# A change to a kernel

A Trainium2 kernel in Tile. Each change is traced through the code before it is run; then its result is given, and at the end why.

## The inputs

From the reference program:

~~~python
D_MODEL = 1024
BATCH = 1
SEQ = 256
DEPTH = 1
D_MIX = D_MODEL
D_POOL = D_MIX // 2
D_ATTN = D_MIX - D_POOL
POOL_WINDOWS = (2, 4, 8, 16)
N_POOL_GROUPS = len(POOL_WINDOWS)
POOL_GROUP_DIM = D_POOL // N_POOL_GROUPS
HEAD_DIM = 64
N_HEADS = D_ATTN // HEAD_DIM
DILATION_PAIRS = ((128, 1), (512, 4), (2048, 16))
Q_BLOCK = 128
D_PROJ_IN = D_POOL + 3 * D_ATTN
D_FF = 2816
N_MOD = 9
EPS = 1e-6
DEPTH_2 = 2
N_MIXERS = 2
N_HEADS_2 = D_MODEL // HEAD_DIM
MIX_WIDTH = N_HEADS_2 * HEAD_DIM
N_KV_A = max(1, N_HEADS_2 // 8)
N_KV_B = max(1, N_HEADS_2 // 4)
WINDOW = 128
MOBA_BLOCK = 256
MOBA_TOPK = 3
MOBA_Q_CHUNK = 16
ROPE_THETA = 10000.0
NORM_EPS = 1e-5
NEG = -1e30
N_LAYERS_A = (DEPTH_2 + 1) // 2
N_LAYERS_B = DEPTH_2 // 2
IN_A = 2 * MIX_WIDTH + 2 * N_KV_A * HEAD_DIM
IN_B = 2 * MIX_WIDTH + 2 * N_KV_B * HEAD_DIM
_drawn_inputs = setup_inputs
def setup_inputs(seed=0):
    out = dict(first_inputs(seed))
    for name, value in second_inputs(seed + 1).items():
        if name != "x":
            out[name + "_2"] = value
    return out
def setup_inputs(seed=0):
    import zlib
    import numpy as np
    out = dict(_drawn_inputs(seed))
    spreads = {}
    factors = {'b_ada': 2.69,
     'g_ffn1': 7.367,
     'g_mix': 4.872,
     'pool_scale': 5.284,
     'g_ffn2': 7.279,
     'norm_g_2': 8.0,
     'sinks_a_2': 5.317,
     'final_g_2': 2.943}
    for name, (base, spread) in spreads.items():
        noise = np.random.default_rng([zlib.crc32(name.encode()), seed]).standard_normal(out[name].shape)
        drawn = base * np.exp(spread * noise) if base else spread * noise
        out[name] = jnp.asarray(drawn.astype(out[name].dtype))
    for name, factor in factors.items():
        out[name] = (out[name] * factor).astype(out[name].dtype)
    return out
~~~

## The kernel

This version passes the check below.

~~~python
from contextlib import ExitStack
import concourse.bass as bass
import concourse.tile as tile
from concourse import mybir
from concourse._compat import with_exitstack
F32 = mybir.dt.float32
F32R = mybir.dt.float32r
AF = mybir.ActivationFunctionType
OP = mybir.AluOpType
AX = mybir.AxisListType
S = 256
D = 1024
NCH = 11
@with_exitstack
def tile_two_blocks(ctx: ExitStack, tc: tile.TileContext, a, out: bass.AP):
    nc = tc.nc
    pe, act, dve, pool, sp = nc.tensor, nc.scalar, nc.vector, nc.gpsimd, nc.sync
    const = ctx.enter_context(tc.tile_pool(name="const", bufs=1))
    resid = ctx.enter_context(tc.tile_pool(name="resid", bufs=1))
    wraw = ctx.enter_context(tc.tile_pool(name="wraw", bufs=5))
    whi = ctx.enter_context(tc.tile_pool(name="whi", bufs=8))
    wlo = ctx.enter_context(tc.tile_pool(name="wlo", bufs=8))
    p4 = ctx.enter_context(tc.tile_pool(name="p4", bufs=12))
    p2 = ctx.enter_context(tc.tile_pool(name="p2", bufs=24))
    gtp = ctx.enter_context(tc.tile_pool(name="gtp", bufs=2))
    small = ctx.enter_context(tc.tile_pool(name="small", bufs=32))
    ps_mm = ctx.enter_context(tc.tile_pool(name="ps_mm", bufs=4, space=bass.MemoryType.PSUM))
    ps_tp = ctx.enter_context(tc.tile_pool(name="ps_tp", bufs=2, space=bass.MemoryType.PSUM))
    ps_sc = ctx.enter_context(tc.tile_pool(name="ps_sc", bufs=2, space=bass.MemoryType.PSUM))
    def b4(shape, dt=F32):
        return p4.tile(shape, dt, tag="b4", name="b4")
    def b2(shape, dt=F32):
        return p2.tile(shape, dt, tag="b2", name="b2")
    def sm(n):
        return small.tile([128, 16], F32, tag="sm", name="sm")[:, :n]
    def psum_mm():
        return ps_mm.tile([128, 512], F32, tag="mm", name="mm")
    def psum_tp():
        return ps_tp.tile([128, 4, 128], F32, tag="tp", name="tp")
    def psum_sc():
        return ps_sc.tile([128, 512], F32, tag="sc", name="sc")
    def cload(shape, src, name):
        t = const.tile(shape, F32, name=name)
        sp.dma_start(t, src)
        return t
    def row_bcast(src_row, n):
        return bass.AP(tensor=src_row.tensor, offset=src_row.offset, ap=[[0, 128], [1, n]])
    flip = [0]
    def evac(out, in_):
        flip[0] ^= 1
        if flip[0]:
            act.activation(out=out, in_=in_, func=AF.Copy)
        else:
            dve.tensor_copy(out, in_)
    def wload(src):
        raw = wraw.tile([128, 1024], F32, tag="raw", name="raw")
        sp.dma_start(raw, src)
        hi = whi.tile([128, 1024], F32R, tag="hi", name="hi")
        act.activation(out=hi, in_=raw, func=AF.Copy)
        lo = wlo.tile([128, 1024], F32R, tag="lo", name="lo")
        dve.tensor_tensor(out=lo, in0=raw, in1=hi.bitcast(F32), op=OP.subtract)
        return hi, lo
    def mm3(o, xh, xl, wh, wl, start, stop):
        pe.matmul(o, lhsT=xh, rhs=wh, start=start, stop=False)
        pe.matmul(o, lhsT=xh, rhs=wl, start=False, stop=False)
        pe.matmul(o, lhsT=xl, rhs=wh, start=False, stop=stop)
    h = [resid.tile([128, D], F32, name=f"h{t}") for t in range(2)]
    cT = cload([128, 8], a["c"], "cT")
    sp.dma_start(h[0], a["x"][0:128])
    sp.dma_start(h[1], a["x"][128:256])
    ident = cload([128, 128], a["ident"], "ident")
    bcol = cload([128, 3, 2, 8], a["b_col"], "bcol")
    gcol = cload([128, 5, 8], a["g_col"], "gcol")
    neg_half = const.tile([128, 1], F32, name="neg_half")
    pool.memset(neg_half, -0.5)
    ones = const.tile([128, 128], F32, name="ones")
    pool.memset(ones, 1.0)
    cs = const.tile([128, 8], F32, name="cs")
    act.activation(out=cs, in_=cT, func=AF.Silu)
    late = {}
    def load_late():
        late["rope"] = cload([128, 2, 3, 32], a["rope"], "rope")
        late["mask"] = cload([128, 2, 256], a["mask"], "mask")
        late["pscale"] = cload([128, 4], a["pool_scale"], "pscale")
        sk = const.tile([128, 16], F32, name="sinks")
        sp.dma_start(sk, row_bcast(a["sinks"], 16))
        late["sinks"] = sk
    def ada_units(chunk):
        acc = b4([128, 1024])
        for k in range(8):
            raw = wraw.tile([128, 1024], F32, tag="raw", name="raw")
            sp.dma_start(raw, a["w_ada"][chunk, k])
            if k == 0:
                dve.tensor_scalar(acc, raw, cs[:, 0:1], None, op0=OP.mult)
            else:
                dve.scalar_tensor_tensor(
                    out=acc, in0=raw, scalar=cs[:, k:k + 1], in1=acc, op0=OP.mult, op1=OP.add
                )
            if k < 7:
                yield None
        yield acc
    def ada_cols(acc):
        o = small.tile([128, 16], F32, tag="sm", name="sm")
        for hf in range(2):
            tp = psum_tp()
            for j in range(4):
                pe.transpose(tp[:, j, :], acc[:, hf * 512 + j * 128: hf * 512 + (j + 1) * 128], ident)
            dve.tensor_reduce(out=o[:, hf * 4:hf * 4 + 4], in_=tp, op=OP.add, axis=AX.X)
        return o[:, 0:8]
    A = [const.tile([128, 8], F32, name=f"A{i}") for i in range(3)]
    SH = [const.tile([128, 8], F32, name=f"SH{i}") for i in range(3)]
    GT = {}
    def fin_sh(i, acc):
        dve.tensor_tensor(out=SH[i], in0=ada_cols(acc), in1=bcol[:, i, 0], op=OP.add)
    def fin_sc(i, acc):
        t = sm(8)
        dve.tensor_tensor(out=t, in0=ada_cols(acc), in1=bcol[:, i, 1], op=OP.add)
        dve.scalar_tensor_tensor(out=A[i], in0=t, scalar=1.0, in1=gcol[:, i], op0=OP.add, op1=OP.mult)
    def fin_gt(i, acc):
        f = 1.0 if i == 1 else 0.5
        br = b4([128, 1024])
        sp.dma_start(br, row_bcast(a["b_ada"][3 * i + 2], 1024))
        g = gtp.tile([128, 1024], F32, tag="gt", name="gt")
        for hf in range(2):
            sl = slice(hf * 512, hf * 512 + 512)
            ps = psum_sc()
            pe.matmul(ps, lhsT=ones, rhs=acc[:, sl], start=True, stop=True)
            dve.tensor_tensor(out=g[:, sl], in0=br[:, sl], in1=ps, op=OP.add)
            if f != 1.0:
                dve.tensor_scalar(g[:, sl], g[:, sl], f, None, op0=OP.mult)
        GT[i] = g
    def ada_task(kind, i):
        chunk = 3 * i + {"sh": 0, "sc": 1, "gt": 2}[kind]
        for acc in ada_units(chunk):
            if acc is not None:
                {"sh": fin_sh, "sc": fin_sc, "gt": fin_gt}[kind](i, acc)
            yield
    def chain(*tasks):
        for k, i in tasks:
            yield from ada_task(k, i)
    def rms(ss0, ss1, eps):
        v = sm(1)
        dve.scalar_tensor_tensor(out=v, in0=ss0, scalar=eps, in1=ss1, op0=OP.add, op1=OP.add)
        r = sm(1)
        pool.tensor_tensor(out=r, in0=v, in1=neg_half, op=OP.pow)
        return r
    def sumsq(src, hf):
        junk = b2([128, 512])
        ss = sm(1)
        act.activation(out=junk, in_=src[:, hf * 512:hf * 512 + 512], func=AF.Square,
                       scale=1.0 / 32.0, accum_out=ss)
        return ss
    def split_T(src, scale=None, shift=None):
        tp = psum_tp()
        for j in range(4):
            pe.transpose(tp[:, j, :], src[:, j * 128:(j + 1) * 128], ident)
        hi = b2([128, 4, 128], F32R)
        lo = b2([128, 4, 128], F32R)
        if scale is None:
            act.activation(out=hi, in_=tp, func=AF.Copy)
            dve.tensor_tensor(out=lo, in0=tp, in1=hi.bitcast(F32), op=OP.subtract)
            return hi, lo
        n = b2([128, 4, 128])
        for j in range(4):
            if shift is None:
                dve.tensor_scalar(n[:, j], tp[:, j], scale[:, j:j + 1], None, op0=OP.mult)
            else:
                dve.tensor_scalar(n[:, j], tp[:, j], scale[:, j:j + 1], shift[:, j:j + 1],
                                  op0=OP.mult, op1=OP.add)
        act.activation(out=hi, in_=n, func=AF.Copy)
        dve.tensor_tensor(out=lo, in0=n, in1=hi.bitcast(F32), op=OP.subtract)
        return hi, lo
    def norm_T(src, rstd, scale, shift):
        res = []
        for hf in range(2):
            xh = b2([128, 512])
            dve.tensor_scalar(xh, src[:, hf * 512:hf * 512 + 512], rstd, None, op0=OP.mult)
            res.append(split_T(xh, scale[:, hf * 4:hf * 4 + 4],
                               None if shift is None else shift[:, hf * 4:hf * 4 + 4]))
        return res
    def proj(nT, units, n):
        ps = psum_mm()
        kpu = 1024 // n
        for k in range(8):
            hi, lo = units[k // kpu]
            hi = hi.rearrange("p (k n) -> p k n", n=n)[:, k % kpu]
            lo = lo.rearrange("p (k n) -> p k n", n=n)[:, k % kpu]
            xh, xl = nT[k // 4]
            mm3(ps[:, :n], xh[:, k % 4], xl[:, k % 4], hi, lo, k == 0, k == 7)
        return ps[:, :n]
    def down(w, xT, nk, defer, epilogue, step=None):
        acc = [[psum_mm() for _ in range(2)] for _ in range(2)]
        def go(t, k, u):
            xh, xl = xT(t, k)
            hi, lo = u
            for x, w_, st, sp_ in ((xh, hi, k == 0, False), (xh, lo, False, False),
                                   (xl, hi, False, k == nk - 1)):
                for hf in range(2):
                    pe.matmul(acc[t][hf], lhsT=x, rhs=w_[:, hf * 512:hf * 512 + 512],
                              start=st, stop=sp_)
        for k in range(nk - defer):
            u = wload(w[k])
            for t in range(2):
                go(t, k, u)
            if step is not None:
                step(k)
        us = [wload(w[k]) for k in range(nk - defer, nk)]
        for t in range(2):
            for k in range(nk - defer, nk):
                go(t, k, us[k - nk + defer])
            epilogue(t, acc[t])
    def residual(t, acc, gate):
        ss = []
        for hf in range(2):
            sl = slice(hf * 512, hf * 512 + 512)
            if gate is not None:
                tmp = b2([128, 512])
                dve.tensor_tensor(out=tmp, in0=gate[:, sl], in1=acc[hf], op=OP.mult)
                dve.tensor_tensor(out=h[t][:, sl], in0=h[t][:, sl], in1=tmp, op=OP.add)
            else:
                dve.tensor_tensor(out=h[t][:, sl], in0=h[t][:, sl], in1=acc[hf], op=OP.add)
            ss.append(sumsq(h[t], hf))
        return ss
    def ffn(nT, wgu, wdn, epilogue, side, per_chunk):
        hT = []
        for c in range(NCH):
            us = [wload(wgu[c, u]) for u in range(4)]
            hc = (b2([128, 2, 256], F32R), b2([128, 2, 256], F32R)) if False else b4([128, 2, 2, 256], F32R)
            hT.append(hc)
            for t in range(2):
                ps = proj(nT[t], us, 512)
                s = small_row.tile([128, 256], F32, tag="silu", name="silu")
                act.activation(out=s, in_=ps[:, 0:256], func=AF.Silu)
                f = small_row.tile([128, 256], F32, tag="ff", name="ff")
                dve.tensor_tensor(out=f, in0=s, in1=ps[:, 256:512], op=OP.mult)
                tp = psum_tp()
                for j in range(2):
                    pe.transpose(tp[:, j, :], f[:, j * 128:(j + 1) * 128], ident)
                sl = slice(t * 128, t * 128 + 128)
                act.activation(out=hc[:, 0, :, sl], in_=tp[:, 0:2], func=AF.Copy)
                dve.tensor_tensor(out=hc[:, 1, :, sl], in0=tp[:, 0:2],
                                  in1=hc[:, 0, :, sl].bitcast(F32), op=OP.subtract)
            for _ in range(per_chunk):
                next(side, None)
        def xT(t, k):
            sl = slice(t * 128, t * 128 + 128)
            return hT[k // 2][:, 0, k % 2, sl], hT[k // 2][:, 1, k % 2, sl]
        for _ in side:
            pass
        down(wdn, xT, 22, 6, epilogue)
    small_row = ctx.enter_context(tc.tile_pool(name="small_row", bufs=2))
    def rope_apply(ps, nh, t):
        n = nh * 64
        cos = late["rope"][:, t, 0].unsqueeze(1).unsqueeze(1).to_broadcast([128, nh, 2, 32])
        v = ps.rearrange("p (h e i) -> p h e i", h=nh, e=2)
        t1 = b2([128, 512])[:, :n].rearrange("p (h e i) -> p h e i", h=nh, e=2)
        t2 = b2([128, 512])[:, :n].rearrange("p (h e i) -> p h e i", h=nh, e=2)
        dve.tensor_tensor(out=t1, in0=v, in1=cos, op=OP.mult)
        for e in range(2):
            sn = late["rope"][:, t, 1 + e].unsqueeze(1).to_broadcast([128, nh, 32])
            dve.tensor_tensor(out=t2[:, :, e], in0=v[:, :, 1 - e], in1=sn, op=OP.mult)
        dve.tensor_tensor(out=t1, in0=t1, in1=t2, op=OP.add)
        return t1.rearrange("p h e i -> p (h e i)")
    def q_prep(ps, t, rope):
        src = rope_apply(ps, 8, t) if rope else ps
        v = src.rearrange("p (h d) -> p h d", h=8)
        hl = b4([128, 8, 2, 64], F32R)
        act.activation(out=hl[:, :, 0], in_=v, func=AF.Copy)
        dve.tensor_tensor(out=hl[:, :, 1], in0=v, in1=hl[:, :, 0].bitcast(F32), op=OP.subtract)
        qT = b4([128, 8, 128], F32R)
        for g in range(2):
            tp = psum_tp()
            for j in range(4):
                pe.transpose(tp[:, j, :],
                             hl[:, g * 4 + j].rearrange("p a d -> p (a d)").bitcast(F32), ident)
            evac(qT[:, g * 4:g * 4 + 4], tp)
        return qT
    def k_prep(ps, nk, t, rope, kT):
        src = rope_apply(ps, nk, t) if rope else ps
        v = src.rearrange("p (h d) -> p h d", h=nk)
        for g in range((nk + 3) // 4):
            m = min(4, nk)
            vb = v[:, g * 4:g * 4 + m].unsqueeze(2).to_broadcast([128, m, 2, 64])
            kh = b2([128, 4, 2, 64], F32R)[:, :m]
            kl = b2([128, 4, 2, 64], F32R)[:, :m]
            act.activation(out=kh, in_=vb, func=AF.Copy)
            dve.tensor_tensor(out=kl, in0=vb, in1=kh.bitcast(F32), op=OP.subtract)
            for part, kk in enumerate((kh, kl)):
                tp = psum_tp()
                for j in range(m):
                    pe.transpose(tp[:, j, :], kk[:, j].rearrange("p a d -> p (a d)").bitcast(F32), ident)
                evac(kT[g][part][:, :m, t * 128:t * 128 + 128], tp[:, :m])
    def attn_batch(kind, t, qT, h0, i0, nh, grp, kT, v, o):
        nk = 128 * (t + 1)
        nb = t + 1
        ps = psum_sc().rearrange("p (h k) -> p h k", k=nk)
        for i in range(nh):
            kv = (h0 + i0 + i) // grp
            for part in range(2):
                pe.matmul(ps[:, i], lhsT=qT[:, i0 + i], rhs=kT[kv // 4][part][:, kv % 4, 0:nk],
                          start=part == 0, stop=part == 1)
        s = b2([128, 512]).rearrange("p (h k) -> p h k", k=nk)
        if kind == "dil":
            bias = late["dil"][(h0 + i0) // 4][:, (h0 + i0) % 4:(h0 + i0) % 4 + nh, 256 - nk:]
        else:
            bias = late["mask"][:, 0 if kind == "slide" else 1, 256 - nk:].unsqueeze(1).to_broadcast(
                [128, nh, nk])
        dve.tensor_tensor(out=s, in0=ps, in1=bias, op=OP.add)
        mx = sm(nh)
        dve.tensor_reduce(out=mx, in_=s, op=OP.max, axis=AX.X)
        nm = sm(nh)
        sk = late["sinks"][:, h0 + i0:h0 + i0 + nh]
        if kind == "slide":
            dve.scalar_tensor_tensor(out=mx, in0=mx, scalar=0.125, in1=sk, op0=OP.mult, op1=OP.max)
            dve.tensor_scalar(nm, mx, -1.0, None, op0=OP.mult)
        else:
            dve.tensor_scalar(nm, mx, -0.125, None, op0=OP.mult)
        den = sm(nh)
        for i in range(nh):
            act.activation(out=s[:, i], in_=s[:, i], func=AF.Exp, bias=nm[:, i:i + 1], scale=0.125,
                           accum_out=den[:, i:i + 1])
        if kind == "slide":
            es = sm(nh)
            dve.tensor_tensor(out=es, in0=sk, in1=nm, op=OP.add)
            act.activation(out=es, in_=es, func=AF.Exp)
            dve.tensor_tensor(out=den, in0=den, in1=es, op=OP.add)
        rd = sm(nh)
        dve.reciprocal(out=rd, in_=den)
        tp = psum_tp()
        for i in range(nh):
            for b in range(nb):
                pe.transpose(tp[:, i * nb + b, :], s[:, i, b * 128:(b + 1) * 128], ident)
        pT = b2([128, 4, 128])
        evac(pT, tp)
        po = psum_sc()[:, :nh * 64].rearrange("p (h d) -> p h d", d=64)
        for i in range(nh):
            kv = (h0 + i0 + i) // grp
            for b in range(nb):
                pe.matmul(po[:, i], lhsT=pT[:, i * nb + b], rhs=v[b][:, kv * 64:kv * 64 + 64],
                          start=b == 0, stop=b == nb - 1)
        dve.tensor_tensor(out=o[:, i0:i0 + nh], in0=po,
                          in1=rd.unsqueeze(2).to_broadcast([128, nh, 64]), op=OP.mult)
    def attn(kind, t, qT, h0, grp, kT, v):
        o = b2([128, 8, 64])
        nh = 4 // (t + 1)
        for i0 in range(0, 8, nh):
            attn_batch(kind, t, qT, h0, i0, nh, grp, kT, v, o)
        return o
    def mixer(nT, epilogue, side):
        load_late()
        late["dil"] = []
        kT = [(b4([128, 4, 256], F32R), b4([128, 4, 256], F32R)) for _ in range(2)]
        qT, v, u = [None, None], [None, None], [None, None]
        def chunk(c):
            us = [wload(a["w_in"][c, i]) for i in range(4)]
            for t in range(2):
                yield t, proj(nT[t], us, 512)
                next(side, None)
        for t, ps in chunk(0):
            k_prep(ps, 8, t, False, kT)
        for t, ps in chunk(1):
            qT[t] = q_prep(ps, t, False)
        for g in range(2):
            d = b4([128, 4, 256])
            sp.dma_start(d, a["dil"][g])
            late["dil"].append(d)
        for t, ps in chunk(2):
            v[t] = b2([128, 512])
            evac(v[t], ps)
        o = [attn("dil", t, qT[t], 0, 1, kT, v) for t in range(2)]
        for t, ps in chunk(3):
            u[t] = b2([128, 512])
            evac(u[t], ps)
        wp = b2([128, 4, 128])
        sp.dma_start(wp, a["w_pool"])
        pm = [b4([128, 4, 256]), b2([128, 4, 128])]
        sp.dma_start(pm[0], a["pm0"])
        sp.dma_start(pm[1], a["pm1"])
        yT = b4([128, 4, 256])
        yh = b4([128, 4, 256], F32R)
        yl = b4([128, 4, 256], F32R)
        for g in range(4):
            ps = psum_sc()[:, 0:256]
            pe.matmul(ps, lhsT=u[0][:, g * 128:(g + 1) * 128], rhs=pm[0][:, g], start=True, stop=False)
            pe.matmul(ps[:, 128:], lhsT=u[1][:, g * 128:(g + 1) * 128], rhs=pm[1][:, g],
                      start=False, stop=True)
            pooled = b2([128, 256])
            evac(pooled, ps)
            ps2 = psum_sc()[:, 0:256]
            pe.matmul(ps2, lhsT=wp[:, g], rhs=pooled, start=True, stop=True)
            dve.tensor_scalar(yT[:, g], ps2, late["pscale"][:, g:g + 1], None, op0=OP.mult)
        act.activation(out=yh, in_=yT, func=AF.Copy)
        dve.tensor_tensor(out=yl, in0=yT, in1=yh.bitcast(F32), op=OP.subtract)
        oT = [split_T(o[t].rearrange("p h d -> p (h d)")) for t in range(2)]
        def xT(t, k):
            if k < 4:
                sl = slice(t * 128, t * 128 + 128)
                return yh[:, k, sl], yl[:, k, sl]
            return oT[t][0][:, k - 4], oT[t][1][:, k - 4]
        for _ in side:
            pass
        down(a["w_out"], xT, 8, 6, epilogue)
    def layer(kind, nT, win, nkv, wout, epilogue):
        grp = 16 // nkv
        kT = [(b4([128, 4, 256], F32R), b4([128, 4, 256], F32R))]
        v = [None, None]
        qT = {}
        oT = {}
        def chunk(c, n):
            us = [wload(win[c][i]) for i in range(n * 8 // 1024)]
            for t in range(2):
                yield t, proj(nT[t], us, n)
        for t, ps in chunk(0, nkv * 128):
            k_prep(ps[:, :nkv * 64], nkv, t, True, kT)
            v[t] = b2([128, 512])
            evac(v[t][:, :nkv * 64], ps[:, nkv * 64:])
        for c in range(2):
            for t, ps in chunk(1 + c, 512):
                qT[c, t] = q_prep(ps, t, True)
        o = {}
        gz = {}
        def zc(c):
            for t, ps in chunk(3 + c, 512):
                e = b2([128, 512])
                act.activation(out=e, in_=ps, func=AF.Exp, scale=-1.0)
                dve.tensor_scalar(e, e, 1.0, None, op0=OP.add)
                dve.reciprocal(out=e, in_=e)
                dve.tensor_tensor(out=e, in0=e, in1=ps, op=OP.mult)
                gz[c, t] = e
        def heads(c):
            for t in range(2):
                o[c, t] = attn(kind, t, qT[c, t], 8 * c, grp, kT, v)
        heads(0)
        zc(0)
        heads(1)
        zc(1)
        for t in range(2):
            for c in range(2):
                ov = o[c, t].rearrange("p h d -> p (h d)")
                dve.tensor_tensor(out=ov, in0=ov, in1=gz[c, t], op=OP.mult)
                oT[c, t] = split_T(ov)
        def xT(t, k):
            hi, lo = oT[k // 4, t]
            return hi[:, k % 4], lo[:, k % 4]
        down(wout, xT, 8, 6, epilogue)
    side0 = chain(("sc", 0), ("sh", 0))
    for _ in side0:
        pass
    nT = {}
    for t in range(2):
        ss = [sumsq(h[t], hf) for hf in range(2)]
        nT[t] = norm_T(h[t], rms(ss[0], ss[1], 1e-6), A[0], SH[0])
    def mod_epilogue(i):
        def ep(t, acc):
            ss = residual(t, acc, GT[i])
            if i < 2:
                nT[t] = norm_T(h[t], rms(ss[0], ss[1], 1e-6), A[i + 1], SH[i + 1])
            else:
                r = rms(ss[0], ss[1], 1e-6)
                for hf in range(2):
                    sl = slice(hf * 512, hf * 512 + 512)
                    dve.scalar_tensor_tensor(out=h[t][:, sl], in0=h[t][:, sl], scalar=r,
                                             in1=late["gfin"][:, sl], op0=OP.mult, op1=OP.mult)
                s2 = [sumsq(h[t], hf) for hf in range(2)]
                nT[t] = norm_T(h[t], rms(s2[0], s2[1], 1e-5), gcol[:, 3], None)
        return ep
    ffn(dict(nT), a["w1_gu"], a["w1_down"], mod_epilogue(0),
        chain(("gt", 0), ("sc", 1), ("sh", 1), ("gt", 1)), 3)
    mixer(dict(nT), mod_epilogue(1), chain(("sc", 2), ("sh", 2)))
    late["gfin"] = gtp.tile([128, 1024], F32, tag="gt", name="gfin")
    sp.dma_start(late["gfin"], row_bcast(a["g_final"], 1024))
    ffn(dict(nT), a["w2_gu"], a["w2_down"], mod_epilogue(2), chain(("gt", 2)), 1)
    def ep_a(t, acc):
        ss = residual(t, acc, None)
        nT[t] = norm_T(h[t], rms(ss[0], ss[1], 1e-5), gcol[:, 4], None)
    layer("slide", dict(nT), a["w_in_a"], 2, a["w_out2"][0], ep_a)
    fg = gtp.tile([128, 1024], F32, tag="gt", name="fg")
    sp.dma_start(fg, row_bcast(a["final_g"], 1024))
    def ep_b(t, acc):
        ss = residual(t, acc, None)
        r = rms(ss[0], ss[1], 1e-5)
        for hf in range(2):
            sl = slice(hf * 512, hf * 512 + 512)
            o = b2([128, 512])
            dve.scalar_tensor_tensor(out=o, in0=h[t][:, sl], scalar=r, in1=fg[:, sl],
                                     op0=OP.mult, op1=OP.mult)
            sp.dma_start(out[t * 128:t * 128 + 128, sl], o)
    layer("moba", dict(nT), a["w_in_b"], 4, a["w_out2"][1], ep_b)
def _layouts(i):
    import numpy as np
    def C(x):
        return np.ascontiguousarray(x)
    def units(w):
        n = w.shape[1]
        r = 1024 // n
        return C(w.reshape(8 // r, r, 128, n).transpose(0, 2, 1, 3).reshape(8 // r, 128, 1024))
    def gate_up(g, u):
        g = g.reshape(4, 2, 128, NCH, 256)
        u = u.reshape(4, 2, 128, NCH, 256)
        w = np.stack([g, u], axis=4)
        return C(w.transpose(3, 0, 2, 1, 4, 5).reshape(NCH, 4, 128, 1024))
    d = {}
    d["x"] = C(i["x"].reshape(256, 1024))
    d["c"] = C(i["c"].reshape(8, 128).T)
    d["w_ada"] = C(i["w_ada"].reshape(8, 128, 9, 1024).transpose(2, 0, 1, 3))
    b = i["b_ada"].reshape(9, 1024)
    d["b_ada"] = C(b)
    d["b_col"] = C(b.reshape(3, 3, 8, 128)[:, 0:2].transpose(3, 0, 1, 2))
    g = np.stack([i["g_ffn1"].reshape(-1), i["g_mix"].reshape(-1), i["g_ffn2"].reshape(-1),
                  i["norm_g_2"][0], i["norm_g_2"][1]])
    d["g_col"] = C(g.reshape(5, 8, 128).transpose(2, 0, 1))
    d["w1_gu"] = gate_up(i["w1_gate"][0], i["w1_up"][0])
    d["w1_down"] = C(i["w1_down"].reshape(22, 128, 1024))
    d["w2_gu"] = gate_up(i["w2_gate"][0], i["w2_up"][0])
    d["w2_down"] = C(i["w2_down"].reshape(22, 128, 1024))
    w = i["w_in"][0]
    d["w_in"] = C(np.stack([units(w[:, o:o + 512]) for o in (1024, 512, 1536, 0)]))
    d["w_pool"] = C(i["w_pool"][0].transpose(1, 0, 2))
    d["pool_scale"] = C(i["pool_scale"].reshape(4, 128).T)
    d["w_out"] = C(i["w_out"].reshape(8, 128, 1024))
    w = i["w_in_a_2"][0]
    d["w_in_a0"] = units(w[:, 1024:1280])
    d["w_in_a1"] = C(np.stack([units(w[:, o:o + 512]) for o in (0, 512, 1280, 1792)]))
    w = i["w_in_b_2"][0]
    d["w_in_b0"] = units(w[:, 1024:1536])
    d["w_in_b1"] = C(np.stack([units(w[:, o:o + 512]) for o in (0, 512, 1536, 2048)]))
    d["w_out2"] = C(i["w_out_2"].reshape(2, 8, 128, 1024))
    d["sinks"] = C(i["sinks_a_2"].reshape(1, 16))
    d["g_final"] = C(i["g_final"].reshape(1, 1024))
    d["final_g"] = C(i["final_g_2"].reshape(1, 1024))
    return d
def _constants():
    import numpy as np
    f = np.float32
    d = {"ident": np.eye(128, dtype=f)}
    pos = np.arange(256, dtype=f)
    inv = np.power(f(10000.0), -np.arange(0, 64, 2, dtype=f) / f(64)).astype(f)
    ang = pos[:, None] * inv[None, :]
    cos, sin = np.cos(ang).astype(f), np.sin(ang).astype(f)
    r = np.stack([cos, -sin, sin], axis=1).reshape(2, 128, 3, 32)
    d["rope"] = np.ascontiguousarray(r.transpose(1, 0, 2, 3))
    q = np.arange(128)[:, None] + 128
    s = np.arange(256)[None, :]
    delta = q - s
    m = np.zeros((128, 2, 256), f)
    m[:, 0][(delta < 0) | (delta >= 128)] = -1e30
    m[:, 1][delta < 0] = -1e30
    d["mask"] = m
    mult = (delta <= 128).astype(np.int64) + (delta % 4 == 0) + (delta % 16 == 0)
    ok = (delta >= 0) & (mult > 0)
    lm = np.log(np.maximum(mult, 1).astype(np.float64))
    dil = np.full((8, 128, 256), -1e30, f)
    for hd in range(8):
        slope = 2.0 ** (-(hd + 1))
        dil[hd][ok] = (8.0 * (lm - slope * delta))[ok].astype(f)
    d["dil"] = np.ascontiguousarray(dil.reshape(2, 4, 128, 256).transpose(0, 2, 1, 3))
    pm = np.zeros((4, 256, 256), np.float64)
    for g, w in enumerate((2, 4, 8, 16)):
        for t in range(256):
            lo = max(0, t - w + 1)
            pm[g, lo:t + 1, t] = 1.0 / min(t + 1, w)
            pm[g, t, t] -= 1.0
    pm = pm.astype(f)
    d["pm0"] = np.ascontiguousarray(pm[:, :128, :].transpose(1, 0, 2))
    d["pm1"] = np.ascontiguousarray(pm[:, 128:, 128:].transpose(1, 0, 2))
    return d
def kernel(**inputs):
    import numpy as _np
    import concourse.bacc as _bacc
    import concourse.tile as _tile
    from concourse import mybir as _mybir
    from concourse.bass_utils import run_bass_kernel_spmd as _run
    arrays = _layouts({k: _np.asarray(v) for k, v in inputs.items()})
    arrays.update(_constants())
    nc = _bacc.Bacc("TRN2", target_bir_lowering=False, num_devices=1)
    ap = {}
    for k, v in arrays.items():
        ap[k] = nc.dram_tensor(f"in_{k}_dram", v.shape, _mybir.dt.from_np(v.dtype), kind="ExternalInput").ap()
    for n in "ab":
        a0, a1 = ap[f"w_in_{n}0"], ap[f"w_in_{n}1"]
        ap[f"w_in_{n}"] = [a0] + [a1[j] for j in range(4)]
    out = nc.dram_tensor("out_0_dram", (1, 256, 1024), _mybir.dt.float32, kind="ExternalOutput").ap()
    with _tile.TileContext(nc) as tc:
        tile_two_blocks(tc, ap, out[0])
    r = _run(nc, [{f"in_{k}_dram": v for k, v in arrays.items()}], core_ids=[0])
    return r.results[0]["out_0_dram"]
~~~

## The check

Each version is built for the chip and then run in the instruction-level simulator with its race detector on. The run must end, and the outputs must be finite and agree with the reference within bounds. A version can fail by a data race, a semaphore race, a deadlock, NaN or inf, wrong values, a read of memory that it has not written, or a refusal by the build. The simulator fills memory that was never written with NaN and refuses most reads of bytes that still belong to an earlier tile. Tile gives a tile its slot at its first write; tiles of one tag take their slots in the order in which the code first writes them, while other ready work may be reordered; a deadlock over slots is found when the kernel is built.

## Change 1, to the kernel above

~~~diff
--- before.py
+++ after.py
@@ -21,7 +21,7 @@
     whi = ctx.enter_context(tc.tile_pool(name="whi", bufs=8))
     wlo = ctx.enter_context(tc.tile_pool(name="wlo", bufs=8))
     p4 = ctx.enter_context(tc.tile_pool(name="p4", bufs=12))
-    p2 = ctx.enter_context(tc.tile_pool(name="p2", bufs=24))
+    p2 = ctx.enter_context(tc.tile_pool(name="p2", bufs=23))
     gtp = ctx.enter_context(tc.tile_pool(name="gtp", bufs=2))
     small = ctx.enter_context(tc.tile_pool(name="small", bufs=32))
     ps_mm = ctx.enter_context(tc.tile_pool(name="ps_mm", bufs=4, space=bass.MemoryType.PSUM))
@@ -77,14 +77,23 @@
     pool.memset(ones, 1.0)
     cs = const.tile([128, 8], F32, name="cs")
     act.activation(out=cs, in_=cT, func=AF.Silu)
+    cs32 = const.tile([128, 8, 32], F32, name="cs32")
+    dve.tensor_copy(cs32, cs.unsqueeze(2).to_broadcast([128, 8, 32]))
+    sel = const.tile([128, 1], F32, name="sel")
+    pool.memset(sel, 0.0)
+    for g in range(4):
+        pool.memset(sel[32 * g:32 * g + 1], 1.0)
+    identR = const.tile([128, 128], F32R, name="identR")
+    dve.tensor_copy(identR, ident)
     late = {}
     def load_late():
-        late["rope"] = cload([128, 2, 3, 32], a["rope"], "rope")
+        late["rope"] = cload([128, 2, 2, 3, 32], a["rope"], "rope")
         late["mask"] = cload([128, 2, 256], a["mask"], "mask")
         late["pscale"] = cload([128, 4], a["pool_scale"], "pscale")
         sk = const.tile([128, 16], F32, name="sinks")
         sp.dma_start(sk, row_bcast(a["sinks"], 16))
-        late["sinks"] = sk
+        dve.tensor_scalar(sk, sk, -1.0, None, op0=OP.mult)
+        late["nsinks"] = sk
     def ada_units(chunk):
         acc = b4([128, 1024])
         for k in range(8):
@@ -177,7 +186,7 @@
             dve.tensor_scalar(xh, src[:, hf * 512:hf * 512 + 512], rstd, None, op0=OP.mult)
             res.append(split_T(xh, scale[:, hf * 4:hf * 4 + 4],
                                None if shift is None else shift[:, hf * 4:hf * 4 + 4]))
-        return res
+        return lambda k: (res[k // 4][0][:, k % 4], res[k // 4][1][:, k % 4])
     def proj(nT, units, n):
         ps = psum_mm()
         kpu = 1024 // n
@@ -185,8 +194,8 @@
             hi, lo = units[k // kpu]
             hi = hi.rearrange("p (k n) -> p k n", n=n)[:, k % kpu]
             lo = lo.rearrange("p (k n) -> p k n", n=n)[:, k % kpu]
-            xh, xl = nT[k // 4]
-            mm3(ps[:, :n], xh[:, k % 4], xl[:, k % 4], hi, lo, k == 0, k == 7)
+            xh, xl = nT(k)
+            mm3(ps[:, :n], xh, xl, hi, lo, k == 0, k == 7)
         return ps[:, :n]
     def down(w, xT, nk, defer, epilogue, step=None):
         acc = [[psum_mm() for _ in range(2)] for _ in range(2)]
@@ -221,25 +230,86 @@
                 dve.tensor_tensor(out=h[t][:, sl], in0=h[t][:, sl], in1=acc[hf], op=OP.add)
             ss.append(sumsq(h[t], hf))
         return ss
-    def ffn(nT, wgu, wdn, epilogue, side, per_chunk):
+    def swiglu(ps, hc, t):
+        s = small_row.tile([128, 256], F32, tag="silu", name="silu")
+        act.activation(out=s, in_=ps[:, 0:256], func=AF.Silu)
+        f = small_row.tile([128, 256], F32, tag="ff", name="ff")
+        dve.tensor_tensor(out=f, in0=s, in1=ps[:, 256:512], op=OP.mult)
+        tp = psum_tp()
+        for j in range(2):
+            pe.transpose(tp[:, j, :], f[:, j * 128:(j + 1) * 128], ident)
+        sl = slice(t * 128, t * 128 + 128)
+        act.activation(out=hc[:, 0, :, sl], in_=tp[:, 0:2], func=AF.Copy)
+        dve.tensor_tensor(out=hc[:, 1, :, sl], in0=tp[:, 0:2],
+                          in1=hc[:, 0, :, sl].bitcast(F32), op=OP.subtract)
+    def new_hc():
+        return b4([128, 2, 2, 256], F32R)
+    def start():
+        xT = [b2([128, 2, 256]) for _ in range(4)]
+        for t in range(2):
+            ss = [sumsq(h[t], hf) for hf in range(2)]
+            r = rms(ss[0], ss[1], 1e-6)
+            for hf in range(2):
+                xh = b2([128, 512])
+                dve.tensor_scalar(xh, h[t][:, hf * 512:hf * 512 + 512], r, None, op0=OP.mult)
+                tp = psum_tp()
+                for j in range(4):
+                    pe.transpose(tp[:, j, :], xh[:, j * 128:(j + 1) * 128], ident)
+                for q in range(2):
+                    act.activation(out=xT[hf * 2 + q][:, :, t * 128:t * 128 + 128],
+                                   in_=tp[:, 2 * q:2 * q + 2], func=AF.Copy)
+        nh = [b2([128, 2, 256], F32R) for _ in range(4)]
+        nl = [b2([128, 2, 256], F32R) for _ in range(4)]
+        acc = [[psum_mm() for _ in range(2)], [psum_mm() for _ in range(2)], [psum_sc() for _ in range(2)]]
+        wc = None
+        for k in range(8):
+            pa = psum_tp().rearrange("p a b -> p (a b)")
+            for u in range(2):
+                raw = wraw.tile([128, 1024], F32, tag="raw", name="raw")
+                sp.dma_start(raw, a["w_ada1"][k, u])
+                for j in range(4):
+                    pe.matmul(pa[32 * j:32 * j + 32, 0:256], lhsT=cs32[:, u * 4 + j],
+                              rhs=raw[:, j * 256:j * 256 + 256], start=u == 0, stop=u == 1)
+            row = small_row.tile([128, 256], F32, tag="silu", name="row")
+            act.activation(out=row, in_=pa[:, 0:256], func=AF.Copy)
+            pc = psum_tp().rearrange("p a b -> p (a b)")
+            for j in range(2):
+                pe.matmul(pc[:, j:j + 1], lhsT=row[:, j * 128:j * 128 + 128], rhs=sel, start=True, stop=True)
+            dve.scalar_tensor_tensor(out=A[0][:, k:k + 1], in0=pc[:, 0:1], scalar=b1[:, k:k + 1],
+                                     in1=gcol[:, 0, k:k + 1], op0=OP.add, op1=OP.mult)
+            dve.tensor_tensor(out=SH[0][:, k:k + 1], in0=pc[:, 1:2], in1=bcol[:, 0, 0, k:k + 1], op=OP.add)
+            n = small_row.tile([128, 256], F32, tag="ff", name="n")
+            dve.tensor_scalar(n, xT[k // 2][:, k % 2], A[0][:, k:k + 1], SH[0][:, k:k + 1],
+                              op0=OP.mult, op1=OP.add)
+            xh, xl = nh[k // 2][:, k % 2], nl[k // 2][:, k % 2]
+            act.activation(out=xh, in_=n, func=AF.Copy)
+            dve.tensor_tensor(out=xl, in0=n, in1=xh.bitcast(F32), op=OP.subtract)
+            wab = wload(a["w1_start"][k])
+            if k % 2 == 0:
+                wc = wload(a["w1_gu"][2, k // 2])
+            for c in range(3):
+                hi, lo = [x[:, c * 512:c * 512 + 512] for x in wab] if c < 2 else \
+                    [x[:, (k % 2) * 512:(k % 2) * 512 + 512] for x in wc]
+                for t in range(2):
+                    sl = slice(t * 128, t * 128 + 128)
+                    mm3(acc[c][t], xh[:, sl], xl[:, sl], hi, lo, k == 0, k == 7)
         hT = []
-        for c in range(NCH):
+        for c in range(3):
+            hT.append(new_hc())
+            for t in range(2):
+                swiglu(acc[c][t], hT[c], t)
+        def view(t):
+            sl = slice(t * 128, t * 128 + 128)
+            return lambda k: (nh[k // 2][:, k % 2, sl], nl[k // 2][:, k % 2, sl])
+        return [view(0), view(1)], hT
+    def ffn(nT, wgu, wdn, epilogue, side, per_chunk, hT=()):
+        hT = list(hT)
+        for c in range(len(hT), NCH):
             us = [wload(wgu[c, u]) for u in range(4)]
-            hc = (b2([128, 2, 256], F32R), b2([128, 2, 256], F32R)) if False else b4([128, 2, 2, 256], F32R)
+            hc = new_hc()
             hT.append(hc)
             for t in range(2):
-                ps = proj(nT[t], us, 512)
-                s = small_row.tile([128, 256], F32, tag="silu", name="silu")
-                act.activation(out=s, in_=ps[:, 0:256], func=AF.Silu)
-                f = small_row.tile([128, 256], F32, tag="ff", name="ff")
-                dve.tensor_tensor(out=f, in0=s, in1=ps[:, 256:512], op=OP.mult)
-                tp = psum_tp()
-                for j in range(2):
-                    pe.transpose(tp[:, j, :], f[:, j * 128:(j + 1) * 128], ident)
-                sl = slice(t * 128, t * 128 + 128)
-                act.activation(out=hc[:, 0, :, sl], in_=tp[:, 0:2], func=AF.Copy)
-                dve.tensor_tensor(out=hc[:, 1, :, sl], in0=tp[:, 0:2],
-                                  in1=hc[:, 0, :, sl].bitcast(F32), op=OP.subtract)
+                swiglu(proj(nT[t], us, 512), hc, t)
             for _ in range(per_chunk):
                 next(side, None)
         def xT(t, k):
@@ -249,34 +319,39 @@
             pass
         down(wdn, xT, 22, 6, epilogue)
     small_row = ctx.enter_context(tc.tile_pool(name="small_row", bufs=2))
-    def rope_apply(ps, nh, t):
+    def rope_apply(ps, nh, t, w):
         n = nh * 64
-        cos = late["rope"][:, t, 0].unsqueeze(1).unsqueeze(1).to_broadcast([128, nh, 2, 32])
+        cos = late["rope"][:, w, t, 0].unsqueeze(1).unsqueeze(1).to_broadcast([128, nh, 2, 32])
         v = ps.rearrange("p (h e i) -> p h e i", h=nh, e=2)
         t1 = b2([128, 512])[:, :n].rearrange("p (h e i) -> p h e i", h=nh, e=2)
         t2 = b2([128, 512])[:, :n].rearrange("p (h e i) -> p h e i", h=nh, e=2)
         dve.tensor_tensor(out=t1, in0=v, in1=cos, op=OP.mult)
         for e in range(2):
-            sn = late["rope"][:, t, 1 + e].unsqueeze(1).to_broadcast([128, nh, 32])
+            sn = late["rope"][:, w, t, 1 + e].unsqueeze(1).to_broadcast([128, nh, 32])
             dve.tensor_tensor(out=t2[:, :, e], in0=v[:, :, 1 - e], in1=sn, op=OP.mult)
         dve.tensor_tensor(out=t1, in0=t1, in1=t2, op=OP.add)
         return t1.rearrange("p h e i -> p (h e i)")
     def q_prep(ps, t, rope):
-        src = rope_apply(ps, 8, t) if rope else ps
+        src = rope_apply(ps, 8, t, 0) if rope else ps
         v = src.rearrange("p (h d) -> p h d", h=8)
         hl = b4([128, 8, 2, 64], F32R)
-        act.activation(out=hl[:, :, 0], in_=v, func=AF.Copy)
-        dve.tensor_tensor(out=hl[:, :, 1], in0=v, in1=hl[:, :, 0].bitcast(F32), op=OP.subtract)
+        if rope:
+            act.activation(out=hl[:, :, 0], in_=v, func=AF.Copy)
+            dve.tensor_tensor(out=hl[:, :, 1], in0=v, in1=hl[:, :, 0].bitcast(F32), op=OP.subtract)
+        else:
+            act.activation(out=hl[:, :, 0], in_=v, func=AF.Copy, scale=-0.125)
+            dve.scalar_tensor_tensor(out=hl[:, :, 1], in0=v, scalar=-0.125,
+                                     in1=hl[:, :, 0].bitcast(F32), op0=OP.mult, op1=OP.subtract)
         qT = b4([128, 8, 128], F32R)
         for g in range(2):
             tp = psum_tp()
             for j in range(4):
-                pe.transpose(tp[:, j, :],
-                             hl[:, g * 4 + j].rearrange("p a d -> p (a d)").bitcast(F32), ident)
+                pe.transpose(tp.bitcast(F32R)[:, j, :],
+                             hl[:, g * 4 + j].rearrange("p a d -> p (a d)"), identR)
             evac(qT[:, g * 4:g * 4 + 4], tp)
         return qT
     def k_prep(ps, nk, t, rope, kT):
-        src = rope_apply(ps, nk, t) if rope else ps
+        src = rope_apply(ps, nk, t, 1) if rope else ps
         v = src.rearrange("p (h d) -> p h d", h=nk)
         for g in range((nk + 3) // 4):
             m = min(4, nk)
@@ -288,40 +363,39 @@
             for part, kk in enumerate((kh, kl)):
                 tp = psum_tp()
                 for j in range(m):
-                    pe.transpose(tp[:, j, :], kk[:, j].rearrange("p a d -> p (a d)").bitcast(F32), ident)
+                    pe.transpose(tp.bitcast(F32R)[:, j, :], kk[:, j].rearrange("p a d -> p (a d)"), identR)
                 evac(kT[g][part][:, :m, t * 128:t * 128 + 128], tp[:, :m])
     def attn_batch(kind, t, qT, h0, i0, nh, grp, kT, v, o):
         nk = 128 * (t + 1)
         nb = t + 1
-        ps = psum_sc().rearrange("p (h k) -> p h k", k=nk)
+        s = b2([128, 512]).rearrange("p (h k) -> p h k", k=nk)
+        nm = sm(nh)
+        den = sm(nh)
+        nsk = late["nsinks"][:, h0 + i0:h0 + i0 + nh]
+        for i1 in range(0, nh, 2):
+            ps = psum_sc().rearrange("p (h k) -> p h k", k=256)
+            for i in range(2):
+                hd = h0 + i0 + i1 + i
+                kv = hd // grp
+                for part in range(2):
+                    pe.matmul(ps[:, i], lhsT=qT[:, i0 + i1 + i], rhs=kT[kv // 4][part][:, kv % 4],
+                              start=part == 0, stop=part == 1)
+            for i in range(i1, i1 + 2):
+                hd = h0 + i0 + i
+                if kind == "dil":
+                    bias = late["dil"][hd // 4][:, hd % 4, 256 - nk:]
+                else:
+                    bias = late["mask"][:, 0 if kind == "slide" else 1, 256 - nk:]
+                dve.tensor_tensor_reduce(
+                    out=s[:, i], in0=ps[:, i - i1, 0:nk], in1=bias, scale=1.0,
+                    scalar=nsk[:, i:i + 1] if kind == "slide" else 3e38,
+                    op0=OP.add, op1=OP.min, accum_out=nm[:, i:i + 1])
         for i in range(nh):
-            kv = (h0 + i0 + i) // grp
-            for part in range(2):
-                pe.matmul(ps[:, i], lhsT=qT[:, i0 + i], rhs=kT[kv // 4][part][:, kv % 4, 0:nk],
-                          start=part == 0, stop=part == 1)
-        s = b2([128, 512]).rearrange("p (h k) -> p h k", k=nk)
-        if kind == "dil":
-            bias = late["dil"][(h0 + i0) // 4][:, (h0 + i0) % 4:(h0 + i0) % 4 + nh, 256 - nk:]
-        else:
-            bias = late["mask"][:, 0 if kind == "slide" else 1, 256 - nk:].unsqueeze(1).to_broadcast(
-                [128, nh, nk])
-        dve.tensor_tensor(out=s, in0=ps, in1=bias, op=OP.add)
-        mx = sm(nh)
-        dve.tensor_reduce(out=mx, in_=s, op=OP.max, axis=AX.X)
-        nm = sm(nh)
-        sk = late["sinks"][:, h0 + i0:h0 + i0 + nh]
-        if kind == "slide":
-            dve.scalar_tensor_tensor(out=mx, in0=mx, scalar=0.125, in1=sk, op0=OP.mult, op1=OP.max)
-            dve.tensor_scalar(nm, mx, -1.0, None, op0=OP.mult)
-        else:
-            dve.tensor_scalar(nm, mx, -0.125, None, op0=OP.mult)
-        den = sm(nh)
-        for i in range(nh):
-            act.activation(out=s[:, i], in_=s[:, i], func=AF.Exp, bias=nm[:, i:i + 1], scale=0.125,
+            act.activation(out=s[:, i], in_=s[:, i], func=AF.Exp, bias=nm[:, i:i + 1], scale=-1.0,
                            accum_out=den[:, i:i + 1])
         if kind == "slide":
             es = sm(nh)
-            dve.tensor_tensor(out=es, in0=sk, in1=nm, op=OP.add)
+            dve.tensor_tensor(out=es, in0=nm, in1=nsk, op=OP.subtract)
             act.activation(out=es, in_=es, func=AF.Exp)
             dve.tensor_tensor(out=den, in0=den, in1=es, op=OP.add)
         rd = sm(nh)
@@ -332,7 +406,7 @@
                 pe.transpose(tp[:, i * nb + b, :], s[:, i, b * 128:(b + 1) * 128], ident)
         pT = b2([128, 4, 128])
         evac(pT, tp)
-        po = psum_sc()[:, :nh * 64].rearrange("p (h d) -> p h d", d=64)
+        po = psum_mm()[:, :nh * 64].rearrange("p (h d) -> p h d", d=64)
         for i in range(nh):
             kv = (h0 + i0 + i) // grp
             for b in range(nb):
@@ -422,10 +496,8 @@
         def zc(c):
             for t, ps in chunk(3 + c, 512):
                 e = b2([128, 512])
-                act.activation(out=e, in_=ps, func=AF.Exp, scale=-1.0)
-                dve.tensor_scalar(e, e, 1.0, None, op0=OP.add)
-                dve.reciprocal(out=e, in_=e)
-                dve.tensor_tensor(out=e, in0=e, in1=ps, op=OP.mult)
+                act.activation(out=e, in_=ps, func=AF.Tanh, scale=0.5)
+                dve.scalar_tensor_tensor(out=e, in0=e, scalar=1.0, in1=ps, op0=OP.add, op1=OP.mult)
                 gz[c, t] = e
         def heads(c):
             for t in range(2):
@@ -437,19 +509,16 @@
         for t in range(2):
             for c in range(2):
                 ov = o[c, t].rearrange("p h d -> p (h d)")
-                dve.tensor_tensor(out=ov, in0=ov, in1=gz[c, t], op=OP.mult)
+                dve.scalar_tensor_tensor(out=ov, in0=ov, scalar=0.5, in1=gz[c, t], op0=OP.mult, op1=OP.mult)
                 oT[c, t] = split_T(ov)
         def xT(t, k):
             hi, lo = oT[k // 4, t]
             return hi[:, k % 4], lo[:, k % 4]
         down(wout, xT, 8, 6, epilogue)
-    side0 = chain(("sc", 0), ("sh", 0))
-    for _ in side0:
-        pass
+    b1 = const.tile([128, 8], F32, name="b1")
+    dve.tensor_scalar(b1, bcol[:, 0, 1], 1.0, None, op0=OP.add)
+    n0, h0 = start()
     nT = {}
-    for t in range(2):
-        ss = [sumsq(h[t], hf) for hf in range(2)]
-        nT[t] = norm_T(h[t], rms(ss[0], ss[1], 1e-6), A[0], SH[0])
     def mod_epilogue(i):
         def ep(t, acc):
             ss = residual(t, acc, GT[i])
@@ -464,8 +533,8 @@
                 s2 = [sumsq(h[t], hf) for hf in range(2)]
                 nT[t] = norm_T(h[t], rms(s2[0], s2[1], 1e-5), gcol[:, 3], None)
         return ep
-    ffn(dict(nT), a["w1_gu"], a["w1_down"], mod_epilogue(0),
-        chain(("gt", 0), ("sc", 1), ("sh", 1), ("gt", 1)), 3)
+    ffn(n0, a["w1_gu"], a["w1_down"], mod_epilogue(0),
+        chain(("gt", 0), ("sc", 1), ("sh", 1), ("gt", 1)), 4, h0)
     mixer(dict(nT), mod_epilogue(1), chain(("sc", 2), ("sh", 2)))
     late["gfin"] = gtp.tile([128, 1024], F32, tag="gt", name="gfin")
     sp.dma_start(late["gfin"], row_bcast(a["g_final"], 1024))
@@ -503,6 +572,8 @@
     d["x"] = C(i["x"].reshape(256, 1024))
     d["c"] = C(i["c"].reshape(8, 128).T)
     d["w_ada"] = C(i["w_ada"].reshape(8, 128, 9, 1024).transpose(2, 0, 1, 3))
+    w = i["w_ada"].reshape(2, 4, 128, 9, 8, 128)[:, :, :, (1, 0)]
+    d["w_ada1"] = C(w.transpose(4, 0, 2, 1, 3, 5).reshape(8, 2, 128, 1024))
     b = i["b_ada"].reshape(9, 1024)
     d["b_ada"] = C(b)
     d["b_col"] = C(b.reshape(3, 3, 8, 128)[:, 0:2].transpose(3, 0, 1, 2))
@@ -510,6 +581,8 @@
                   i["norm_g_2"][0], i["norm_g_2"][1]])
     d["g_col"] = C(g.reshape(5, 8, 128).transpose(2, 0, 1))
     d["w1_gu"] = gate_up(i["w1_gate"][0], i["w1_up"][0])
+    g = np.concatenate([d["w1_gu"][c].reshape(4, 128, 2, 512).transpose(0, 2, 1, 3) for c in range(2)], axis=3)
+    d["w1_start"] = C(g.reshape(8, 128, 1024))
     d["w1_down"] = C(i["w1_down"].reshape(22, 128, 1024))
     d["w2_gu"] = gate_up(i["w2_gate"][0], i["w2_up"][0])
     d["w2_down"] = C(i["w2_down"].reshape(22, 128, 1024))
@@ -537,22 +610,22 @@
     inv = np.power(f(10000.0), -np.arange(0, 64, 2, dtype=f) / f(64)).astype(f)
     ang = pos[:, None] * inv[None, :]
     cos, sin = np.cos(ang).astype(f), np.sin(ang).astype(f)
-    r = np.stack([cos, -sin, sin], axis=1).reshape(2, 128, 3, 32)
-    d["rope"] = np.ascontiguousarray(r.transpose(1, 0, 2, 3))
+    r = np.stack([cos, -sin, sin], axis=1).reshape(2, 128, 3, 32).transpose(1, 0, 2, 3)
+    d["rope"] = np.ascontiguousarray(np.stack([r * f(-0.125), r], axis=1))
     q = np.arange(128)[:, None] + 128
     s = np.arange(256)[None, :]
     delta = q - s
     m = np.zeros((128, 2, 256), f)
-    m[:, 0][(delta < 0) | (delta >= 128)] = -1e30
-    m[:, 1][delta < 0] = -1e30
+    m[:, 0][(delta < 0) | (delta >= 128)] = 1e30
+    m[:, 1][delta < 0] = 1e30
     d["mask"] = m
     mult = (delta <= 128).astype(np.int64) + (delta % 4 == 0) + (delta % 16 == 0)
     ok = (delta >= 0) & (mult > 0)
     lm = np.log(np.maximum(mult, 1).astype(np.float64))
-    dil = np.full((8, 128, 256), -1e30, f)
+    dil = np.full((8, 128, 256), 1e30, f)
     for hd in range(8):
         slope = 2.0 ** (-(hd + 1))
-        dil[hd][ok] = (8.0 * (lm - slope * delta))[ok].astype(f)
+        dil[hd][ok] = (slope * delta - lm)[ok].astype(f)
     d["dil"] = np.ascontiguousarray(dil.reshape(2, 4, 128, 256).transpose(0, 2, 1, 3))
     pm = np.zeros((4, 256, 256), np.float64)
     for g, w in enumerate((2, 4, 8, 16)):
~~~

### Trace

**1. Hunks in order.**
- `p2` goes from 24 to 23 buffers.
- New constants `cs32`, `sel`, `identR`. `rope` grows to [128,2,2,3,32]. `sinks` is negated in place and renamed `nsinks`.
- `norm_T` returns a lambda, and `proj` calls it.
- New `swiglu`, `new_hc`, `start`. `ffn` accepts three ready `hT` chunks.
- `rope_apply` takes an index `w`. `q_prep` scales q by -0.125. q/k transposes move to F32R.
- `attn_batch` scores heads in pairs over 256 columns, uses `tensor_tensor_reduce` with min, and `po` moves to `psum_mm`.
- The gate uses Tanh. `b1` is added. The first ffn takes 4 side steps per chunk.
- Host layouts: `w_ada1`, `w1_start`, `rope`, positive masks, negated `dil`.

**2. Space in bytes per partition.** `resid` 8192, `wraw` 20480, `whi`+`wlo` 65536, `p4` 49152, `p2` 23×2048 = 47104, `gtp` 8192, `small` 2048, `small_row` 2×2×1024 = 4096. The sum is 204800. Constants padded to 32 bytes: 32+512+192+160+32+512+32 = 1472, then `cs32` 1024, `sel` 32, `identR` 512, `rope` 1536, `mask` 2048, `pscale` 32, `sinks` 64, A and SH 192, `b1` 32. These come to 6944. The total is 211744. The Trainium skill's SBUF page gives about 208 KiB usable, which is 212992. It fits by a little over 1,000 bytes. PSUM stays at 4+2+2 = 8 banks.

**3. Does `p2` with 23 slots still suffice?** In `start`: `xT` 4, `nh` 4, `nl` 4, plus `junk` and `xh`. In `layer` at `heads(1)`: nT 8, v 2, o 4, gz 2, plus `s` and `pT`, giving 18. At the split: o 4, gz 4, oT 8 give 16. In the epilogue: old oT 8 beside new nT 8 and two temporaries per half, under 23. No hold cycle follows.

**4. `p4` in the first ffn, 12 slots.** One `ada_task` has 8 yields, so four tasks need 32 steps. Loop c = 3..10 gives 8×4 = 32, where the old loop gave 33. The last `fin_gt` runs at step 32 in c = 10: `hT` 11 + `acc` 1, and `br` would be a thirteenth. Is that a deadlock? Both `pe.matmul(ps, lhsT=ones, rhs=acc[:, sl]...)` need only `acc` and the two `sc` slots, not `br`. They finish, `acc` is released, and `br` takes its slot. `acc` is first written at step 25 (c = 9), before `hc` of c = 10, and then 12 are held. The cycle does not form.

**5. PSUM in `start`.** `acc` holds 4 `mm` and 2 `sc` slots. Each k takes `pa` then `pc` from the two `tp` slots. `pa` is released by the row copy and `pc` by the two dve reads. None of these readers waits on `acc`. Nothing else asks for `mm` or `sc` until `swiglu` reads `acc`. `small_row` is entered and `b1` assigned before `start()` is called, so the closures resolve.

**6. `pa` accumulation.** For u = 0, j = 0..3, the matmul writes `pa[32*j:32*j+32, 0:256]` with `start`. For u = 1 it adds. Can the start for j = 1 clear the bits for j = 0? The PSUM page of the Trainium skill says the zero region is bank × written quadrants, and each j owns one full quadrant, so no. The lhsT is [128,32] and K is 128 throughout, so no two row tiles write one bank. Output starts 0/32/64/96 are legal column positions. All 128 partitions are written before `row` copies them.

**7. `pc`.** `sel` is zero, then one at partitions 0, 32, 64, 96, so the product sums the four quadrants' rows. Are uninitialised bytes multiplied? `row` and `sel` are fully written. The second `start=True` clears bits but not the data in column 0. Only columns 0 and 1 are read.

**8. `w_ada1` layout.** Axes (u, j, p, chunk, k, 128) with `(1, 0)` put scale first. The transpose gives (k, u, p, j, 2, 128), so `raw[:, j*256:...]` is scale then shift for input row (4u+j)·128+p, matching `cs32[:, u*4+j]`. `pc[:, 0:1]` is scale: (sc + b + 1)·g with `b1`. `pc[:, 1:2]` is shift with `bcol[:, 0, 0]`. Both equal the old formulas.

**9. `xT` and `w1_start`.** `xT[hf*2+q]` receives tp blocks 2q and 2q+1, which are feature blocks 4hf+2q+{0,1}, so block k is `[k // 2][:, k % 2]`. k = 0, 5, 7 give tiles 0, 2, 3. `w1_start[k]` joins chunks 0 and 1, 512 columns each. Chunk 2 uses unit k//2, half k%2, and `wc` from even k stays live for odd k. `mm3` starts at k = 0 and stops at k = 7, each group in its own bank.

**10. Signs of attention.** q carries -0.125 (w = 0 of `rope`, or the Copy scale), k uses w = 1. `s` = -logit + positive mask, and `dil` = slope·delta - lm is minus an eighth of the old table. min(s) = -max, so exp(-s + nm) is right. With sinks, `nm` = min(-sink, min s) and `es` = nm - nsk = sink - max. 1e30 stays finite and exp gives 0. The seed 3e38 is below the fp32 maximum.

**11. Full 256 columns of kT at t = 0.** Who writes columns 128..255? `chunk(0)` calls `k_prep` for both t before any `attn`, in mixer and layer alike. With nkv = 2, kv is 0 or 1 and `[:, :m]` has written those. The reduction reads only `0:nk`. A pair fills 2×256 = 512 columns, one bank, and each head's two parts finish before the next head's start.

**12. `tensor_tensor_reduce` operands.** One PSUM input, one SBUF input, fp32 output, [128,1] fp32 seed. The PSUM page allows a VectorE instruction at most one tensor input from PSUM, and a pointer scalar does not count. The builder's signature is not printed, so this stays a small residual risk. Every column of `nm` is written before Exp.

**13. F32R transposes.** `identR`, `hl`, `kh` and `kl` are all written as F32R, and the output view matches the input's dtype. The data is already rounded, so the transpose and `evac` should lose nothing. The view aliases `tp`, which `evac` reads as F32.

**14. `po` in `psum_mm`.** Attention runs between projections and before `down` takes its four. Earlier projection tiles are released by their readers, so slots come free.

**15. Gate.** 0.5·(tanh(z/2)+1)·z equals z·sigmoid(z). The 0.5 is applied once, at the product with `ov`. `e` is SBUF and `ps` the only PSUM input.

**16. Weighing.** No fault was found. The riskiest new access is the full-width read of `kT` at t = 0, closed by `for t, ps in chunk(0)` filling both halves first. Next come the quadrant writes of `pa`, closed by the per-quadrant zero region. Residual doubt lies in the margin of a little over 1,000 bytes and the reduce instruction's acceptance. The forecast is that the version passes.

Verdict before the run: it passes the check (chance of passing: 86 in 100).

### Result

The version passed the check.

## Why change 1 passed

A near version deadlocked:

~~~text
DeadlockException: Deadlock detected!
Tile b4_1201 (needed by I-1204, InstTensorScalarPtr from kernel.py::103) is waiting for a slot of tag 'b4' (without tag= or offset=, a tile's tag is its name) of pool 'p4' (bufs=12); all of that tag's slots are held by b4_1011, b4_1132, b4_184, b4_185, b4_186, b4_187, b4_602, b4_621, b4_640, b4_683, b4_789, b4_905.
Tile raw_1310 (needed by I-1311, InstDMACopy from kernel.py::101) is waiting for a slot of tag 'raw' (without tag= or offset=, a tile's tag is its name) of pool 'wraw' (bufs=5); all of that tag's slots are held by raw_1202, raw_1205, raw_1208, raw_1211, raw_1307.
[cut]
~~~

From that version to this one (the hunks that bear on the fault; 4 others are left out):

~~~diff
--- before.py
+++ after.py
@@ -256,7 +256,9 @@
                 for j in range(4):
                     pe.transpose(tp[:, j, :], xh[:, j * 128:(j + 1) * 128], ident)
-                act.activation(out=xT[hf][:, :, t * 128:t * 128 + 128], in_=tp, func=AF.Copy)
-        nh = [b4([128, 4, 256], F32R) for _ in range(2)]
-        nl = [b4([128, 4, 256], F32R) for _ in range(2)]
+                for q in range(2):
+                    act.activation(out=xT[hf * 2 + q][:, :, t * 128:t * 128 + 128],
+                                   in_=tp[:, 2 * q:2 * q + 2], func=AF.Copy)
+        nh = [b2([128, 2, 256], F32R) for _ in range(4)]
+        nl = [b2([128, 2, 256], F32R) for _ in range(4)]
         acc = [[psum_mm() for _ in range(2)], [psum_mm() for _ in range(2)], [psum_sc() for _ in range(2)]]
         wc = None
@@ -297,6 +299,8 @@
             for t in range(2):
                 swiglu(acc[c][t], hT[c], t)
-        return [[(nh[i][:, :, t * 128:t * 128 + 128], nl[i][:, :, t * 128:t * 128 + 128])
-                 for i in range(2)] for t in range(2)], hT
+        def view(t):
+            sl = slice(t * 128, t * 128 + 128)
+            return lambda k: (nh[k // 2][:, k % 2, sl], nl[k // 2][:, k % 2, sl])
+        return [view(0), view(1)], hT
     def ffn(nT, wgu, wdn, epilogue, side, per_chunk, hT=()):
         hT = list(hT)
~~~

The tightest place is `p4` (12 slots) in the first `ffn`. The 11 `hT` tiles live until `down`, and one side `acc` makes 12. What keeps this right is `nh = [b2([128, 2, 256], F32R) for _ in range(4)]` and the same line for `nl`. The normalised input, which every `proj` up to c = 10 reads, takes no `b4` slot.

The near version kept `nh` and `nl` as four `b4` tiles. Its message lists 12 holders. They are likely b4_184 to b4_187 for those four, b4_602, b4_621 and b4_640 for the three ready chunks, and the other five for c = 3 to 7. b4_1201 is then the `acc` of ("sh", 1), begun at step 17, after c = 7. The `nh`/`nl` slots come free only after the projection of c = 10. The `hc` tiles from c = 8 on queue behind that `acc` in the tag, and the raw tiles wait too.

Here step 17 finds 8 `hT` tiles. The worst point is step 32, 11 `hT` plus `acc`, with `br` thirteenth. The `ones` matmuls read `acc` without `br`, so `acc` is released.

The deciding rule, slots given in first-write order within a tag, comes from the check's text. The waiting tiles and the held slots come from the message; that the `nh`/`nl` slots stay held up to c = 10 is read from the code.

The trace in hindsight. The forecast was right. Step 4 decided it: 32 side steps, 11 `hT` plus one `acc` in 12 slots, and the slot for `br` freed by the matmuls. Step 3 had counted `nh` and `nl` in `p2`, the placement on which step 4 depends. Recounted: 204800 + 6944 = 211744 bytes, a little over 1,000 under the usable space of about 212,800; old loop 33 steps, new 32. Step 16 ranked the `kT` read above the slot count, yet the near version failed on slots. Step 12 rested on an unprinted builder signature; the pass settles that the builder and simulator accept it, and that the space fits. The chip's behaviour is not run.

To carry over. When a change makes a prologue hand its tiles to a later loop, count those tiles with the loop's accumulating outputs and side tasks in the same tag, up to the last reader of the handed tiles.
